# A change to a kernel

A Trainium2 kernel in Tile. Each change is traced through the code before it is run; then its result is given, and at the end why.

## The inputs

From the reference program:

~~~python
D_MODEL = 2048
BATCH = 1
SEQ = 256
DEPTH = 1
PLE_DIM = 256
D_FF = 5632
DIFF_HEADS = 8
DIFF_HEAD_DIM = 64
DIFF_V_DIM = 2 * DIFF_HEAD_DIM
DIFF_WIDTH = DIFF_HEADS * 2 * DIFF_HEAD_DIM
HGRN_HEADS = 8
HGRN_K = 128
HGRN_V = 128
HGRN_WIDTH = HGRN_HEADS * HGRN_K
HGRN_CHUNK = 64
Q_BLOCK = 128
REL_BUCKETS = 32
REL_MAX_DIST = 128
N_IN = 3 * DIFF_WIDTH + 4 * HGRN_WIDTH + 2 * D_MODEL
EPS = 1e-6
kernel_name = "hybrid_diffattn_hgrn2_macaron_block"
_drawn_inputs = setup_inputs
def setup_inputs(seed: int = 0) -> dict:
    key = jax.random.key(seed)
    ks = jax.random.split(key, 32)
    def nrm(k, shape, scale):
        return jax.random.normal(k, shape, jnp.float32) * scale
    def gain(k, shape):
        return 1.0 + 0.1 * jax.random.normal(k, shape, jnp.float32)
    L = DEPTH
    return {
        'x': nrm(ks[0], (BATCH, SEQ, D_MODEL), 1.0),
        'p': nrm(ks[1], (L, BATCH, SEQ, PLE_DIM), 1.0),
        'ffn1_norm': gain(ks[2], (L, D_MODEL)),
        'ffn1_w_gate': nrm(ks[3], (L, D_MODEL, D_FF), D_MODEL ** -0.5),
        'ffn1_w_up': nrm(ks[4], (L, D_MODEL, D_FF), D_MODEL ** -0.5),
        'ffn1_w_down': nrm(ks[5], (L, D_FF, D_MODEL), D_FF ** -0.5),
        'mix_norm': gain(ks[6], (L, D_MODEL)),
        'w_in': nrm(ks[7], (L, D_MODEL, N_IN), D_MODEL ** -0.5),
        'q_norm': gain(ks[8], (L, DIFF_HEAD_DIM)),
        'k_norm': gain(ks[9], (L, DIFF_HEAD_DIM)),
        'lambda_q1': nrm(ks[10], (L, DIFF_HEAD_DIM), 0.1),
        'lambda_k1': nrm(ks[11], (L, DIFF_HEAD_DIM), 0.1),
        'lambda_q2': nrm(ks[12], (L, DIFF_HEAD_DIM), 0.1),
        'lambda_k2': nrm(ks[13], (L, DIFF_HEAD_DIM), 0.1),
        'diff_subln': gain(ks[14], (L, DIFF_V_DIM)),
        'rel_bias': nrm(ks[15], (REL_BUCKETS, DIFF_HEADS), 0.5),
        'hgrn_lb_logits': nrm(ks[16], (L + 1, HGRN_WIDTH), 0.5),
        'hgrn_norm': gain(ks[17], (L, HGRN_V)),
        'w_branch_a': nrm(ks[18], (L, DIFF_WIDTH, D_MODEL), DIFF_WIDTH ** -0.5),
        'w_branch_b': nrm(ks[19], (L, HGRN_WIDTH, D_MODEL), HGRN_WIDTH ** -0.5),
        'w_out': nrm(ks[20], (L, D_MODEL, D_MODEL), D_MODEL ** -0.5),
        'ffn2_norm': gain(ks[21], (L, D_MODEL)),
        'ffn2_w_gate': nrm(ks[22], (L, D_MODEL, D_FF), D_MODEL ** -0.5),
        'ffn2_w_up': nrm(ks[23], (L, D_MODEL, D_FF), D_MODEL ** -0.5),
        'ffn2_w_down': nrm(ks[24], (L, D_FF, D_MODEL), D_FF ** -0.5),
        'ple_gate_norm': gain(ks[25], (L, D_MODEL)),
        'w_ple_gate': nrm(ks[26], (L, D_MODEL, D_MODEL), D_MODEL ** -0.5),
        'w_ple_proj': nrm(ks[27], (L, PLE_DIM, D_MODEL), PLE_DIM ** -0.5),
        'ple_post_norm': gain(ks[28], (L, D_MODEL)),
    }
def setup_inputs(seed=0):
    import zlib
    import numpy as np
    out = dict(_drawn_inputs(seed))
    spreads = {}
    factors = {'lambda_q1': 200.0,
     'hgrn_lb_logits': 3.654,
     'ple_gate_norm': 3.434,
     'lambda_q2': 60.696,
     'lambda_k2': 26.336}
    for name, (base, spread) in spreads.items():
        noise = np.random.default_rng([zlib.crc32(name.encode()), seed]).standard_normal(out[name].shape)
        drawn = base * np.exp(spread * noise) if base else spread * noise
        out[name] = __import__('jax').numpy.asarray(drawn.astype(out[name].dtype))
    for name, factor in factors.items():
        out[name] = (out[name] * factor).astype(out[name].dtype)
    return out
~~~

## The kernel

This version passes the check below. Parts that the changes do not touch are left out, as marked.

~~~python
import math
from contextlib import ExitStack
import numpy as np
import concourse.bass as bass
import concourse.tile as tile
from concourse import mybir
from concourse._compat import with_exitstack
F32 = mybir.dt.float32
F32R = mybir.dt.float32r
BF16 = mybir.dt.bfloat16
I32 = mybir.dt.int32
AF = mybir.ActivationFunctionType
ALU = mybir.AluOpType
AX = mybir.AxisListType
PSUM = bass.MemoryType.PSUM
DRAM = bass.MemoryType.DRAM
P = 128
SEQ = 256
NT = SEQ // P
D = 2048
KD = D // P
DFF = 5632
NH = 8
HD = 64
VD = 128
PLE = 256
NB = 512
HALF = NB // 2
EPS = 1e-6
BUCKETS = 32
MAX_DIST = 128
NEG = -1e30
LAMBDA_INIT = 0.8 - 0.6 * math.exp(-0.3 * 0)
TOEP = 384
LEVELS = [1, 2, 4, 8, 16, 32, 64]
G_FFN1, G_MIX, G_FFN2, G_PLE = range(4)
S_Q, S_K, S_SUB, S_HG = range(4)
AHEAD = 3
WARM = 10
BANK = {"P2": "C11", "P1": "C12", "P7": "C22", "P6": "C12", "P5": "C12", "P4": "C21", "P3": "C12"}
SEVEN = ["P2", "P1", "P7", "P6", "P5", "P4", "P3"]
KS = 4
HALVES = [(0, 12), (12, 22)]
@with_exitstack
def block_kernel(ctx: ExitStack, tc: tile.TileContext, a: dict, out: bass.AP):
    nc = tc.nc
    ctx.enter_context(tc.manual_schedule())
    base = ctx.enter_context(tc.tile_pool(name="base", bufs=1))
    wp = ctx.enter_context(tc.tile_pool(name="wp", bufs=4))
    psA = ctx.enter_context(tc.tile_pool(name="psA", bufs=4, space=PSUM))
    psT = ctx.enter_context(tc.tile_pool(name="psT", bufs=2, space=PSUM))
    psM = ctx.enter_context(tc.tile_pool(name="psM", bufs=2, space=PSUM))
    dr = ctx.enter_context(tc.tile_pool(name="dr", bufs=1, space=DRAM))
    uid = [0]
    def T(pool, shape, tag, dt=F32, **kw):
        uid[0] += 1
        return pool.tile(shape, dt, tag=tag, name=f"{tag}_{uid[0]}", **kw)
    def tcol(tt):
        return slice(tt * P, (tt + 1) * P)
    def ccol(c):
        return slice(c * NB, (c + 1) * NB)
    plan = []
    def add(w, chunks, groups):
        plan.extend((w, c, g) for c in chunks for g in range(groups))
    KG, HG = KD // 2, NH // 2
    MIX = ["q0", "k0", "v0", "q1", "k1", "v1", "i0", "i1", "a0", "f0", "o0", "f1", "o1", "g0", "g1", "a1", "a2", "a3"]
    FIRST = {"q": 0, "k": 2, "v": 4, "o": 6, "f": 8, "i": 10, "g": 12, "a": 14, "b": 18}
    late = set()
    def add_ffn(gu, down):
        for part, (c0, c1) in enumerate(HALVES):
            for c in range(c0, c1, 2):
                first = [(gu, c, g) for g in range(KS // 2, KG)]
                seven = [(gu, c, p) for p in SEVEN]
                second = [(gu, c + 1, g) for g in range(KS // 2, KG)]
                if c == 0:
                    late.update(range(len(plan), len(plan) + 2 * KG))
                    order = first[:AHEAD]
                    for p, g in zip(seven[:3], first[AHEAD:]):
                        order += [p, g]
                    order += seven[3:5] + [second[0], seven[5], second[1], seven[6]] + second[2:]
                else:
                    order = [i for two in zip(seven, first) for i in two] + seven[-1:] + second
                plan.extend(order)
            plan.extend((down, c, g) for c in range(D // NB) for g in range(c0, c1))
    add_ffn("gu1", "down1")
    for m in MIX:
        add("w_in", [FIRST[m[0]] + int(m[1])], KG)
    add("w_a", range(4), HG)
    for c in range(4):
        add("w_in", [FIRST["b"] + c], KG)
        add("w_b", [c], HG)
    add("w_out", range(4), KG)
    add_ffn("gu2", "down2")
    for c in (0, 1):
        add("w_pg", [c], KG)
        add("w_pp", [2 * c, 2 * c + 1], 1)
    add("w_pg", [2, 3], KG)
    at = [0]
    ready = {}
    before_prep = {}
    fpool = [None]
    sraw = {}
    def load_four(w, c):
        r = sraw[w, c] = {}
        for name, cc, g in (("B21", c, 1), ("B22", c + 1, 1), ("B12", c + 1, 0), ("B11", c, 0)):
            r[name] = T(fpool[0], [P, 2, NB], "four", bufs=4)
            nc.sync.dma_start(r[name], a[w][cc, g])
    def prep_seven(n):
        w, c, p = plan[n]
        r = sraw[w, c]
        def halve(src):
            sh = T(fpool[0], [P, 2, NB], "sh", F32R, bufs=2)
            sl = T(fpool[0], [P, 2, NB], "sl", F32R, bufs=2)
            split(sh, sl, src)
            ready[n] = (sh, sl)
        def minus(dst, x, y):
            nc.vector.tensor_tensor(dst, x, y, op=ALU.subtract)
        if p == "P2":
            halve(r["B21"])
            r["T3"] = T(fpool[0], [P, 2, NB], "sum")
            minus(r["T3"], r["B22"], r["B12"])
        elif p == "P1":
            halve(r["B11"])
            minus(r["B12"], r["B12"], r["B11"])
        elif p == "P7":
            halve(r["T3"])
            r["T2"] = T(fpool[0], [P, 2, NB], "sum")
            minus(r["T2"], r["B22"], r["B12"])
        elif p == "P6":
            halve(r["T2"])
        elif p == "P5":
            halve(r["B12"])
            minus(r["T2"], r["B21"], r["T2"])
        elif p == "P4":
            halve(r["T2"])
        else:
            halve(r["B22"])
    def prep(n):
        if n >= len(plan):
            return
        if n in before_prep:
            for do in before_prep[n]:
                do()
        w, c, g = plan[n]
        if g in SEVEN:
            prep_seven(n)
            return
        raw = T(wp, [P, 2, NB], "raw", bufs=5)
        wh = T(wp, [P, 2, NB], "wh", F32R)
        wl = T(wp, [P, 2, NB], "wl", F32R)
        parts = [slice(0, 1), slice(1, 2)] if n == 0 else [slice(0, 2)]
        for ks in parts:
            nc.sync.dma_start(raw[:, ks, :], a[w][c, g][:, ks, :])
        for ks in parts:
            nc.scalar.copy(wh[:, ks, :], raw[:, ks, :])
            nc.vector.tensor_tensor(wl[:, ks, :], raw[:, ks, :], wh[:, ks, :].bitcast(F32), op=ALU.subtract)
        ready[n] = (wh, wl)
    tasks = []
    owed = [False]
    def spawn(task):
        alive = next(task, "end") != "end"
        if owed[0]:
            advance()
        if alive:
            tasks.append(task)
    def advance():
        owed[0] = False
        for t in list(tasks):
            if next(t, "end") == "end":
                tasks.remove(t)
    def drain():
        while tasks:
            advance()
    WHOLE = slice(0, NB)
    def three(dst, hi, lo, wh, wl, first, last, again=False):
        nc.tensor.matmul(dst, hi, wh, start=first, stop=False, skip_group_check=again)
        nc.tensor.matmul(dst, hi, wl, start=False, stop=False, skip_group_check=again)
        nc.tensor.matmul(dst, lo, wh, start=False, stop=last, skip_group_check=again)
    def group(n, act, first, last, dsts):
        AH, AL, k0 = act[:3]
        wh, wl = ready[n]
        for k2 in range(2):
            kt = 2 * plan[n][2] + k2
            for dst, tt, cols in dsts:
                hi, lo = AH[:, kt - k0, tcol(tt)], AL[:, kt - k0, tcol(tt)]
                three(dst, hi, lo, wh[:, k2, cols], wl[:, k2, cols], first and k2 == 0, last and k2 == 1)
    def begin(item):
        n = at[0]
        assert plan[n] == item, (plan[n], item)
        if owed[0]:
            advance()
        for m in (n + AHEAD - 1, n + AHEAD):
            if m < len(plan) and (m < n + AHEAD) == (m in late and plan[m][2] in SEVEN):
                prep(m)
        at[0] += 1
        owed[0] = True
        return n
    def stream(w, c, groups, act, dsts, held=0, g0=0):
        for g in range(g0, g0 + groups - held):
            n = begin((w, c, g))
            group(n, act, g == g0, g == g0 + groups - 1, dsts)
            if g < g0 + groups - 1:
                advance()
    def pair(w, c, act, copies, done):
        banks, opened, left = {}, set(), {}
        for n in range(at[0], at[0] + len(SEVEN) + KG * 2 - KS):
            cc, g = plan[n][1:]
            for b in [BANK[g]] if g in SEVEN else ["C11", "C21"] if cc == c else ["C12", "C22"]:
                left[b] = left.get(b, 0) + 1
        def bank(b):
            if b not in banks:
                banks[b] = T(psA, [P, NB], "acc")
            left[b] -= 1
            first = b not in opened
            opened.add(b)
            return banks[b], first, left[b] == 0
        while left:
            item = plan[at[0]]
            n = begin(item)
            cc, g = item[1:]
            if g in SEVEN:
                dst, first, last = bank(BANK[g])
                ZH, ZL = act[3:]
                wh, wl = ready[n]
                z = int(g[1]) - 1
                for k2 in range(2):
                    three(dst, ZH[:, z, k2, :], ZL[:, z, k2, :], wh[:, k2, :], wl[:, k2, :],
                          first and k2 == 0, (last or g in copies) and k2 == 1, BANK[g] in ("C12", "C22"))
                if g in copies:
                    copies[g](dst)
            else:
                both = [bank(b) for b in (("C11", "C21") if cc == c else ("C12", "C22"))]
                AH, AL, k0 = act[:3]
                wh, wl = ready[n]
                for k2 in range(2):
                    kt = 2 * g + k2
                    for tt, (dst, first, last) in enumerate(both):
                        hi, lo = AH[:, kt - k0, tcol(tt)], AL[:, kt - k0, tcol(tt)]
                        three(dst, hi, lo, wh[:, k2, :], wl[:, k2, :], first and k2 == 0, last and k2 == 1, cc != c)
            for names in (("C11", "C21"), ("C12", "C22")):
                if all(left.get(b) == 0 for b in names):
                    for b in names:
                        del left[b]
                    spawn(done[names](*[banks[b] for b in names]))
                    break
            else:
                advance()
    def product(w, c, groups, act, g0=0):
        acc = [T(psA, [P, NB], "acc") for _ in range(NT)]
        stream(w, c, groups, act, [(acc[tt], tt, WHOLE) for tt in range(NT)], g0=g0)
        return acc
    def last_product(w, c, groups, act):
        dsts = [(T(psA, [P, NB], "acc"), 0, WHOLE)]
        for cols in (slice(0, HALF), slice(HALF, NB)):
            dsts.append((T(psM, [P, NB], "ms")[:, :HALF], 1, cols))
        stream(w, c, groups, act, dsts, AHEAD)
        for d in dsts:
            for i in range(AHEAD):
                group(at[0] + i, act, False, i == AHEAD - 1, [d])
            yield d
    def split(H, L, src, gain=None):
        if gain is None:
            nc.scalar.copy(H, src)
            nc.vector.tensor_tensor(L, src, H.bitcast(F32), op=ALU.subtract)
        else:
            nc.scalar.activation(H, src, AF.Copy, scale=gain)
            nc.vector.scalar_tensor_tensor(L, src, gain, H.bitcast(F32), op0=ALU.mult, op1=ALU.subtract)
    def inv_rms(ss, n, count, tag):
        m = T(base, [P, n], tag + "m", bufs=2)
        nc.vector.tensor_scalar(m, ss, 1.0 / count, EPS, op0=ALU.mult, op1=ALU.add)
        r = T(base, [P, n], tag + "r", bufs=4)
        nc.gpsimd.tensor_tensor(r, m, neghalf[:, :n], op=ALU.pow)
        return r
    def row_rms(ss4):
        ss = T(base, [P, NT], "ss", bufs=2)
        nc.vector.tensor_reduce(ss, ss4, axis=AX.X, op=ALU.add)
        return inv_rms(ss, NT, D, "row")
    def square_sum(dst, src):
        junk = T(base, [P, NB], "junk", bufs=2)
        nc.scalar.activation(junk, src, AF.Square, accum_out=dst)
    def two_k_tiles(src_of, H, L, kt, gain=None):
        tp = T(psT, [P, 2, SEQ], "tp")
        for i in range(2):
            for tt in range(NT):
                nc.tensor.transpose(tp[:, i, tcol(tt)], src_of(tt, kt + i), ident)
        if gain is None:
            split(H[:, kt : kt + 2, :], L[:, kt : kt + 2, :], tp)
        else:
            for i in range(2):
                split(H[:, kt + i, :], L[:, kt + i, :], tp[:, i, :], gain[:, kt + i : kt + i + 1])
    def transposes(src, n=4, order=None):
        tp = T(psT, [P, 4, P], "tp")
        for i in range(n):
            nc.tensor.transpose(tp[:, i, :], src[:, i * P : (i + 1) * P], ident if order is None else order)
        return tp
    def new_act(seven=False):
        Z = len(SEVEN) * 2 * P
        flat = [T(base, [P, Z + (KD - KS) * SEQ], n, F32R) for n in ("AH", "AL")]
        if not seven:
            return (*[f[:, : KD * SEQ].rearrange("p (k n) -> p k n", n=SEQ) for f in flat], 0)
        rest = [f[:, Z:].rearrange("p (k n) -> p k n", n=SEQ) for f in flat]
        return (*rest, KS, *[f[:, :Z].rearrange("p (z k n) -> p z k n", k=2, n=P) for f in flat])
    def seven_inputs(act, lo, hi, only=None):
        A = {"A11": lo[:, :, tcol(0)], "A21": lo[:, :, tcol(1)], "A12": hi[:, :, tcol(0)], "A22": hi[:, :, tcol(1)]}
        def operand(p, src):
            split(act[3][:, int(p[1]) - 1], act[4][:, int(p[1]) - 1], src)
        def combined(p, name, x, y, op):
            A[name] = T(base, [P, 2, P], "comb", bufs=2)
            nc.vector.tensor_tensor(A[name], A[x], A[y], op=op)
            operand(p, A[name])
        operand("P2", A["A12"])
        operand("P1", A["A11"])
        combined("P7", "S3", "A11", "A21", ALU.subtract)
        combined("P5", "S1", "A21", "A22", ALU.add)
        combined("P6", "S2", "S1", "A11", ALU.subtract)
        operand("P4", A["A22"])
        combined("P3", "S4", "A12", "S2", ALU.subtract)
    def scaled_pair(src, gain):
        dst = T(base, [P, 2, SEQ], "junk", bufs=2)
        for i in range(2):
            nc.scalar.activation(dst[:, i, :], src[:, i, :], AF.Copy, scale=gain[:, i : i + 1])
        return dst
    def new_ss4():
        return T(base, [P, NT, 4], "ss4", bufs=2)
    def residual(acc, c, scale, ss4, act, gain, done=None):
        for tt in range(NT):
            nc.vector.scalar_tensor_tensor(
                x[:, tt, ccol(c)], acc[tt], scale, x[:, tt, ccol(c)], op0=ALU.mult, op1=ALU.add
            )
            square_sum(ss4[:, tt, c : c + 1], x[:, tt, ccol(c)])
        yield
        if c == 0 and act[2]:
            both = []
            for k in (0, 2):
                tp = T(psT, [P, 2, SEQ], "tp")
                for i in range(2):
                    for tt in range(NT):
                        nc.tensor.transpose(tp[:, i, tcol(tt)], x[:, tt, (k + i) * P : (k + i + 1) * P], ident)
                both.append(scaled_pair(tp, gain[:, k : k + 2]))
                yield
            seven_inputs(act, *both)
            return
        for k in (0, 2):
            two_k_tiles(
                lambda tt, i: x[:, tt, (i + act[2]) * P : (i + act[2] + 1) * P],
                act[0], act[1], 4 * c + k - act[2], gain[:, act[2] :],
            )
            if k == 0:
                yield
        if done is not None:
            done(row_rms(ss4))
    def residual_part(acc, c, scale):
        for tt in range(NT):
            nc.vector.scalar_tensor_tensor(
                x[:, tt, ccol(c)], acc[tt], scale, x[:, tt, ccol(c)], op0=ALU.mult, op1=ALU.add
            )
        yield
    rs = [None]
    def set_rs(r):
        rs[0] = r
    def ffn(gu, down, act, gain_next):
        with tc.tile_pool(name=gu, bufs=1) as fp:
            fpool[0] = fp
            n0 = plan.index((gu, 0, SEVEN[0]))
            for n in range(n0, len(plan)):
                if plan[n][0] == gu and plan[n][2] == SEVEN[0]:
                    before_prep.setdefault(n - AHEAD if n > n0 else at[0] + AHEAD, []).append(
                        lambda c=plan[n][1]: load_four(gu, c)
                    )
            nact = ss4 = None
            for part, (c0, c1) in enumerate(HALVES):
                count = 2 * (HALVES[0][1] - HALVES[0][0])
                hH = T(fp, [P, count, SEQ], "hH", F32R)
                hL = T(fp, [P, count, SEQ], "hL", F32R)
                def gated(gate, up, tt, s, h):
                    nc.scalar.activation(s, gate, AF.Silu, scale=rs[0][:, tt : tt + 1])
                    nc.vector.scalar_tensor_tensor(h, up, rs[0][:, tt : tt + 1], s, op0=ALU.mult, op1=ALU.mult)
                def turn(h, k):
                    two_k_tiles(lambda tt, kt: h[tt][:, (kt - k) * P : (kt - k + 1) * P], hH, hL, k)
                def one(c):
                    keep = {}
                    def copy(name):
                        def run(acc):
                            keep[name] = T(fp, [P, NB], name, bufs=2 if name in ("p1", "p7") else 1)
                            nc.scalar.copy(keep[name], acc)
                            if name == "u2":
                                nc.vector.tensor_tensor(keep["p7"], keep["p7"], keep["u2"], op=ALU.add)
                        return run
                    def plus(name, acc):
                        nc.vector.tensor_tensor(keep[name], acc, keep[name], op=ALU.add)
                        return keep[name]
                    def left_chunk(c11, c21):
                        o = [plus("p1", c11), plus("p7", c21)]
                        yield
                        while rs[0] is None:
                            yield
                        for tt in range(NT):
                            gated(o[tt][:, :HALF], o[tt][:, HALF:], tt, o[tt][:, :HALF], o[tt][:, HALF:])
                        yield
                        turn([t[:, HALF:] for t in o], 2 * (c - c0))
                    def right_chunk(c12, c22):
                        e = T(fp, [P, NB], "e")
                        if rs[0] is None:
                            nc.scalar.copy(e, c12)
                            c12 = e
                        else:
                            gated(c12[:, :HALF], c12[:, HALF:], 0, e[:, :HALF], e[:, HALF:])
                        o = plus("u4", c22)
                        yield
                        while rs[0] is None:
                            yield
                        if c12 is e:
                            gated(e[:, :HALF], e[:, HALF:], 0, e[:, :HALF], e[:, HALF:])
                        gated(o[:, :HALF], o[:, HALF:], 1, o[:, :HALF], o[:, HALF:])
                        yield
                        yield
                        turn([e[:, HALF:], o[:, HALF:]], 2 * (c - c0) + 2)
                    pair(
                        gu, c, act, {"P1": copy("p1"), "P7": copy("p7"), "P6": copy("u2"), "P5": copy("u4")},
                        {("C11", "C21"): left_chunk, ("C12", "C22"): right_chunk},
                    )
                for c in range(c0, c1, 2):
                    one(c)
                if part:
                    nact = new_act(False)
                    ss4 = new_ss4()
                for c in range(D // NB):
                    acc = product(down, c, c1 - c0, (hH, hL, 2 * c0), c0)
                    if part:
                        spawn(residual(acc, c, 0.5, ss4, nact, gain_next, set_rs if c == 3 else None))
                    else:
                        spawn(residual_part(acc, c, 0.5))
        return nact
    gains = T(base, [P, 4, KD], "gains")
    nc.sync.dma_start(gains, a["gains"])
    neghalf = T(base, [P, 16], "neghalf")
    nc.vector.memset(neghalf, -0.5)
    warm = T(base, [P, NB], "warm", BF16)
    nc.vector.memset(warm, 0.0)
    spin = T(psM, [P, NB], "ms")
    for _ in range(WARM):
        nc.tensor.matmul(spin, warm[:, :P], warm, start=True, stop=True)
    nc.scalar.activation(T(base, [P, 1], "one"), neghalf[:, 0:1], AF.Silu)
    smalls = T(base, [P, 5], "small")
    small, gsub = smalls[:, 0:4], smalls[:, 4:5]
    ident = T(base, [P, P], "ident")
    x = T(base, [P, NT, D], "x")
    ss4 = new_ss4()
    act = new_act(True)
    def load_xT(g):
        xT = T(base, [P, 2, SEQ], "junk", bufs=2)
        nc.sync.dma_start(xT, a["xT"][:, 2 * g : 2 * g + 2, :])
        for i in range(2):
            kt = 2 * g + i
            split(act[0][:, kt - KS, :], act[1][:, kt - KS, :], xT[:, i, :], gains[:, G_FFN1, kt : kt + 1])
    def load_seven():
        both = []
        for g in range(2):
            xT = T(base, [P, 2, SEQ], "junk", bufs=2)
            nc.sync.dma_start(xT, a["xT"][:, 2 * g : 2 * g + 2, :])
            for i in range(2):
                kt = 2 * g + i
                nc.scalar.activation(xT[:, i, :], xT[:, i, :], AF.Copy, scale=gains[:, G_FFN1, kt : kt + 1])
            both.append(xT)
        seven_inputs(act, *both)
    def load_x(tt, c):
        nc.sync.dma_start(x[:, tt, ccol(c)], a["x"][tcol(tt), ccol(c)])
    first_pair = plan.index(("gu1", 2, SEVEN[0]))
    for g in range(KS // 2, KG):
        before_prep[plan.index(("gu1", 0, g))] = [lambda g=g: load_xT(g)]
    before_prep.setdefault(AHEAD, []).insert(0, load_seven)
    for g in range(KG):
        before_prep.setdefault(first_pair - KG + g, []).append(lambda g=g: load_x(*divmod(g, 4)))
    for n in range(AHEAD):
        prep(n)
    nc.scalar.dma_start(ident, a["ident"])
    nc.scalar.dma_start(small, a["small"])
    def first_sums():
        for _ in range(first_pair - KG):
            yield
        for tt in range(NT):
            for c in range(4):
                square_sum(ss4[:, tt, c : c + 1], x[:, tt, ccol(c)])
                yield
        set_rs(row_rms(ss4))
    spawn(first_sums())
    act = ffn("gu1", "down1", act, gains[:, G_MIX])
    mid = ctx.enter_context(ExitStack())
    mp = mid.enter_context(tc.tile_pool(name="mid", bufs=1))
    GA = T(mp, [P, NT, D], "GA")
    V = T(mp, [P, NT, NH * VD], "V")
    yaH = T(mp, [P, NH, SEQ], "yaH", F32R)
    yaL = T(mp, [P, NH, SEQ], "yaL", F32R)
    nc.vector.tensor_scalar(gsub, small[:, S_SUB : S_SUB + 1], 1.0 - LAMBDA_INIT, None, op0=ALU.mult)
    def mix(m):
        return product("w_in", FIRST[m[0]] + int(m[1]), KG, act)
    def rcol(tt):
        return rs[0][:, tt : tt + 1]
    def spread(r, groups, width):
        return r.rearrange("p (g o) -> p g o", o=1).to_broadcast([P, groups, width])
    def copy_scaled(acc, dst, c):
        for tt in range(NT):
            nc.scalar.activation(dst[:, tt, ccol(c)], acc[tt], AF.Copy, scale=rcol(tt))
        yield
    def gate(acc, dst, c):
        for tt in range(NT):
            nc.scalar.activation(dst[:, tt, ccol(c)], acc[tt], AF.Sigmoid, scale=rcol(tt))
        yield
    def branch_input(y, H, L, gain):
        for k in range(0, NH, 2):
            tp = T(psT, [P, 2, SEQ], "tp")
            for i in range(2):
                for tt in range(NT):
                    nc.tensor.transpose(tp[:, i, tcol(tt)], y[:, tt, (k + i) * P : (k + i + 1) * P], ident)
            split(H[:, k : k + 2, :], L[:, k : k + 2, :], tp, gain)
            yield
    with tc.tile_pool(name="att", bufs=1) as ap:
# ... lines 518 to 523 left out
        def make_bias():
# ... lines 525 to 533 left out
            yield
            pv = T(psM, [P, NB], "ms")
            nc.tensor.matmul(pv[:NH, :TOEP], relb, hot, start=True, stop=True)
            vec = T(ap, [NH, TOEP], "hot")
            nc.scalar.copy(vec, pv[:NH, :TOEP])
            toep = dr.tile([NH, TOEP], F32, tag="toep", name="toep")
# ... lines 540 to 547 left out
            nc.vector.scalar_tensor_tensor(
                neglam, lexp[:, 1:2], -LAMBDA_INIT, lexp[:, 0:1], op0=ALU.add, op1=ALU.subtract
            )
            have.add("bias")
        have = set()
        def normed(acc, dst, c, gain, key):
            rr = []
            for tt in range(NT):
# ... lines 556 to 558 left out
                nc.vector.tensor_reduce(ss, sq, axis=AX.X, op=ALU.add)
                rr.append(inv_rms(ss, 8, HD, "qk"))
            yield
            yield
# ... lines 563 to 570 left out
            for tt in range(NT):
                tp = transposes(t[tt].rearrange("p g d -> p (g d)"), order=flip if dst is qT else None)
                nc.scalar.activation(dst[:, 4 * c : 4 * c + 4, tcol(tt)], tp, AF.Copy, scale=gain)
                yield
            have.add(key)
        PARTS = ((0, slice(0, SEQ), slice(0, SEQ)), (1, slice(SEQ, 3 * P), slice(P, SEQ)))
        def head(h, ya):
# ... lines 578 to 581 left out
            for j in range(2):
                hs = slice(j * HD, (j + 1) * HD)
                sp = T(psM, [P, NB], "ms")
                nc.tensor.matmul(sp[:, 0:SEQ], qT[hs, h, P:SEQ], kT[hs, h, :], start=True, stop=True)
                nc.tensor.matmul(sp[:, SEQ : SEQ + P], qT[hs, h, 0:P], kT[hs, h, 0:P], start=True, stop=True)
                sps.append(sp)
            yield
            for j in range(2):
# ... lines 590 to 603 left out
            rl = T(ap, [P, 2], "rl", bufs=2)
            nc.vector.tensor_scalar(rl, rr[:, 1, :], neglam, None, op0=ALU.mult)
            for part, cs, _ in PARTS:
                nc.vector.tensor_scalar(e[:, 1, cs], e[:, 1, cs], rl[:, part : part + 1], None, op0=ALU.mult)
                nc.vector.scalar_tensor_tensor(
                    e[:, 0, cs], e[:, 0, cs], rr[:, 0, part : part + 1], e[:, 1, cs], op0=ALU.mult, op1=ALU.add
# ... lines 610 to 615 left out
            yield
            while f"v{h // 4}" not in have:
                yield
            op = T(psT, [P, 4, P], "tp")
# ... lines 620 to 624 left out
        def attention():
            ya = T(ap, [P, NT, NH * VD], "ya")
            for h in range(NH):
                while not {f"q{h // 4}", f"k{h // 4}", "bias"} <= have:
                    yield
                spawn(head(h, ya))
                for _ in range(4):
                    yield
# ... lines 633 to 647 left out
            yield
            yield from branch_input(ya, yaH, yaL, gsub)
        spawn(make_bias())
        for m in MIX[:9]:
            acc = mix(m)
            c = int(m[1])
            if m[0] in "qk":
                which = "qk".index(m[0])
                spawn(normed(acc, (qT, kT)[which], c, small[:, S_Q + which : S_Q + which + 1], m))
            elif m[0] == "v":
                spawn(copy_scaled(acc, dv, c))
                have.add(m)
                if c == 0:
                    spawn(attention())
            elif m[0] == "i":
                spawn(copy_scaled(acc, V, c))
            else:
                spawn(gate(acc, GA, c))
        acc_f0 = mix("f0")
        drain()
    sgp = mid.enter_context(tc.tile_pool(name="sgp", bufs=1))
    SG = T(sgp, [P, NT, NH * VD], "SG")
    with tc.tile_pool(name="hg", bufs=1) as hp:
        masks = T(hp, [P, len(LEVELS), 64], "masks", I32)
        nc.gpsimd.dma_start(masks, a["masks"])
        lb2 = T(hp, [P, 2, NH], "lb2")
# ... lines 674 to 677 left out
        def lower_bound():
            yield
            nc.vector.tensor_tensor(lmax, lb2[:, 0, :], lb2[:, 1, :], op=ALU.max)
            for r in range(2):
                nc.vector.tensor_tensor(lb2[:, r, :], lb2[:, r, :], lmax, op=ALU.subtract)
            nc.scalar.activation(lb2, lb2, AF.Exp)
            nc.vector.tensor_tensor(lmax, lb2[:, 0, :], lb2[:, 1, :], op=ALU.add)
            nc.vector.reciprocal(lmax, lmax)
            nc.vector.tensor_tensor(lb, lb2[:, 0, :], lmax, op=ALU.mult)
            nc.vector.tensor_scalar(omlb, lb, -1.0, 1.0, op0=ALU.mult, op1=ALU.add)
        def silu(acc, tt, dst):
            nc.scalar.activation(dst, acc[tt], AF.Sigmoid, scale=rcol(tt))
            nc.vector.scalar_tensor_tensor(dst, acc[tt], rcol(tt), dst, op0=ALU.mult, op1=ALU.mult)
        def forget(acc, g, f, k):
            t = [T(hp, [P, NB], "tok", bufs=2) for _ in range(NT)]
# ... lines 693 to 704 left out
        def query(acc, g, q, then):
            t = [T(hp, [P, NB], "tok", bufs=2) for _ in range(NT)]
            for tt in range(NT):
                silu(acc, tt, t[tt])
            yield
            for tt in range(NT):
                nc.scalar.copy(q[:, :, tt, :], transposes(t[tt]))
                yield
            yield from then
        def silu_og(acc, c):
            for tt in range(NT):
                silu(acc, tt, SG[:, tt, ccol(c)])
            yield
        def halves(t, m):
            return t.rearrange("p h t (b u m) -> p (h t b) u m", u=2, m=m)
        def scores(f, k, q, A, off):
            for tt in range(NT):
                dp = T(psM, [P, 4, P], "ms")
                for i in range(4):
                    nc.tensor.matmul(dp[:, i, :], k[:, i, tt, :], q[:, i, tt, :], start=True, stop=True)
# ... lines 725 to 728 left out
            S = T(hp, [P, 4, NT, P], "S")
            nc.vector.memset(S, 1.0)
            for li, m in enumerate(LEVELS):
# ... lines 732 to 735 left out
                if m == 1:
                    km = k
                else:
                    km = T(hp, [P, 4, NT, P], "km")
                    nc.vector.tensor_tensor(km, k, S, op=ALU.mult)
# ... lines 741 to 745 left out
                yield
                lp = T(psM, [P, 4, NT, 64], "ms")
                q4 = qm.rearrange("p b m -> p (b m)").rearrange("p (h t n) -> p h t n", t=NT, n=64)
                for i in range(4):
# ... lines 750 to 760 left out
            yield
            lp = T(psM, [P, 4, P], "ms")
            for i in range(4):
                nc.tensor.matmul(lp[:, i, :], km[:, i, :], qm[:, i, :], start=True, stop=True)
            nc.scalar.copy(off, lp)
        def outputs(A, off, g):
            for tt in range(NT):
                op = T(psM, [P, 4, VD], "ms")
                for i in range(4):
                    vs = slice((4 * g + i) * VD, (4 * g + i + 1) * VD)
# ... lines 771 to 787 left out
        def recurrence(g, f, k, q):
            A = T(hp, [P, 4, NT, P], "A", bufs=2)
            off = T(hp, [P, 4, P], "off", bufs=2)
            yield from scores(f, k, q, A, off)
            scored[g] = (A, off)
            busy[0] = False
        scored = {}
        busy = [False]
        def start_recurrence(g, f, k, q):
            while busy[0]:
                yield
            busy[0] = True
            yield from recurrence(g, f, k, q)
# ... lines 801 to 816 left out
        def finish():
            for g in range(2):
                while g not in scored:
                    yield
                yield from outputs(*scored[g], g)
        spawn(finish())
        def branch_a(acc, c):
            for tt in range(NT):
                nc.vector.tensor_tensor(GA[:, tt, ccol(c)], GA[:, tt, ccol(c)], acc[tt], op=ALU.mult)
            yield
# ... lines 827 to 830 left out
    with tc.tile_pool(name="mrg", bufs=1) as gp:
# ... lines 832 to 836 left out
        def gate_b(acc):
            for tt in range(NT):
                nc.scalar.activation(gb[tt], acc[tt], AF.Sigmoid, scale=rcol(tt))
            yield
        def branch_b(acc, c):
            for tt in range(NT):
                nc.vector.tensor_tensor(gb[tt], gb[tt], acc[tt], op=ALU.mult)
                nc.vector.tensor_tensor(GA[:, tt, ccol(c)], GA[:, tt, ccol(c)], gb[tt], op=ALU.add)
            yield
            for k in (0, 2):
                two_k_tiles(lambda tt, kt: GA[:, tt, kt * P : (kt + 1) * P], mH, mL, 4 * c + k)
                if k == 0:
                    yield
# ... lines 850 to 855 left out
        ss4 = new_ss4()
# ... lines 857 to 861 left out
    with tc.tile_pool(name="ple", bufs=1) as pp:
# ... lines 863 to 870 left out
        def split_p():
            yield
            split(*pact[:2], pT)
        def embed(acc, c):
            for tt in range(NT):
                square_sum(pss[:, tt, c : c + 1], acc[tt])
                nc.vector.tensor_tensor(pg[:, tt, ccol(c)], acc[tt], gpost[:, ccol(c)], op=ALU.mult)
            if c == 3:
                r = row_rms(pss)
                yield
                yield
                for tt in range(NT):
                    nc.vector.tensor_scalar(pg[:, tt, :], pg[:, tt, :], r[:, tt : tt + 1], None, op0=ALU.mult)
                pr[0] = r
            yield
        def finish_chunk(dsts, c, queue):
            o = []
            for acc, tt, cols in dsts:
                o.append(T(pp, [P, NB], "o", bufs=4)[:, : cols.stop - cols.start])
                nc.scalar.activation(o[-1], acc, AF.Sigmoid, scale=rcol(tt))
            while pr[0] is None:
                yield
            for t, (_, tt, cols) in zip(o, dsts):
                xs = slice(c * NB + cols.start, c * NB + cols.stop)
                nc.vector.tensor_tensor(t, t, pg[:, tt, xs], op=ALU.mult)
                nc.vector.tensor_tensor(t, t, x[:, tt, xs], op=ALU.add)
                queue.dma_start(out[tcol(tt), xs], t)
        def gate_chunk(c):
            acc = product("w_pg", c, KG, act)
            spawn(finish_chunk([(acc[tt], tt, WHOLE) for tt in range(NT)], c, nc.gpsimd))
# ... lines 901 to 909 left out
def _blocks(w):
    k, n = w.shape
    return np.ascontiguousarray(w.reshape(k // (2 * P), 2, P, n // NB, NB).transpose(3, 0, 2, 1, 4))
def _gate_up(gate, up):
    k, n = gate.shape
    both = np.stack([gate.reshape(k, n // HALF, HALF), up.reshape(k, n // HALF, HALF)], axis=2)
    return _blocks(both.reshape(k, 2 * n))
def _feature_major(w):
    n, m = w.shape
    return np.ascontiguousarray(w.reshape(n // P, P, m).transpose(1, 0, 2))
def _buckets(dist):
    n = np.maximum(dist, 0)
    exact = BUCKETS // 2
    nf = np.maximum(n, 1).astype(np.float32)
    large = exact + (
        np.log(nf / np.float32(exact)) / np.float32(math.log(MAX_DIST / exact)) * np.float32(BUCKETS - exact)
    ).astype(np.int32)
    return np.where(n < exact, n, np.minimum(large, BUCKETS - 1))
def _constants():
    j = np.arange(TOEP)
    dist = SEQ - 1 - j
    hot = np.zeros((BUCKETS + 1, TOEP), np.float32)
    ok = dist >= 0
    hot[_buckets(dist)[ok], j[ok]] = 1.0
    hot[BUCKETS, ~ok] = NEG
    s = np.arange(P)[:, None]
    t = np.arange(64)[None, :]
    masks = np.stack([(s // (2 * m) == t // m) & (s % (2 * m) < m) for m in LEVELS], axis=1).astype(np.int32)
    return hot, masks
def _layout(v):
# ... lines 940 to 944 left out
    small = np.stack(
        [np.tile(v["q_norm"][0], 2), np.tile(v["k_norm"][0], 2), v["diff_subln"][0], v["hgrn_norm"][0]], axis=1
# ... lines 947 to 972 left out
def build(arrays):
    import concourse.bacc as bacc
    nc = bacc.Bacc("TRN2", target_bir_lowering=False, num_devices=1, dynamic_dma_scratch_size=4096)
    aps = {
        n: nc.dram_tensor(f"in_{n}", w.shape, mybir.dt.from_np(w.dtype), kind="ExternalInput").ap()
        for n, w in arrays.items()
    }
    out = nc.dram_tensor("out_y", (SEQ, D), F32, kind="ExternalOutput").ap()
    with tile.TileContext(nc) as tc:
        block_kernel(tc, aps, out)
    return nc
def kernel(**inputs):
    from concourse.bass_utils import run_bass_kernel_spmd
    arrays = _layout(inputs)
    nc = build(arrays)
    r = run_bass_kernel_spmd(nc, [{f"in_{n}": w for n, w in arrays.items()}], core_ids=[0])
    return r.results[0]["out_y"].reshape(1, SEQ, D)
~~~

## The check

Each version is built for the chip and then run in the instruction-level simulator with its race detector on. The run must end, and the outputs must be finite and agree with the reference within bounds. A version can fail by a data race, a semaphore race, a deadlock, NaN or inf, wrong values, a read of memory that it has not written, or a refusal by the build. The simulator fills memory that was never written with NaN and refuses most reads of bytes that still belong to an earlier tile. Tile gives a tile its slot at its first write; tiles of one tag take their slots in the order in which the code first writes them, while other ready work may be reordered; a deadlock over slots is found when the kernel is built. The race detector takes semaphore waits and drains, with what follows from them, as order. Queue order serves between TensorE's matmuls and transposes, except in the row-tile case below; on another engine it does not order a compute instruction's write after an earlier compute instruction's read, whatever the distance. It also counts as data races, when nothing orders them, two engines on one PSUM bank and 32-partition quadrant, reads included; two matmuls from different row tiles of one tiling mode into one bank and quadrant; and two Pool instructions in which different Q7 cores both read or both write the same 16 partitions, the cores being counted from each operand's start partition. A wait on an engine's compute instruction covers its earlier compute instructions. Most reads of SBUF or PSUM bytes last written under another tensor's name are refused, padding included.

## Change 1, to the kernel above

~~~diff
--- before.py
+++ after.py
@@ -38,6 +38,9 @@
 AHEAD = 3
 WARM = 10
 BANK = {"P2": "C11", "P1": "C12", "P7": "C22", "P6": "C12", "P5": "C12", "P4": "C21", "P3": "C12"}
+SEVEN_LATE = ["P7", "P1", "P6", "P5", "P2", "P4", "P3"]
+LEADS = {0: 5, 2: 3, 4: 2, 6: 1}
+APART = {**BANK, "P1": "U", "P6": "U", "P5": "U"}
 SEVEN = ["P2", "P1", "P7", "P6", "P5", "P4", "P3"]
 KS = 4
 HALVES = [(0, 12), (12, 22)]
@@ -65,22 +68,18 @@
     KG, HG = KD // 2, NH // 2
     MIX = ["q0", "k0", "v0", "q1", "k1", "v1", "i0", "i1", "a0", "f0", "o0", "f1", "o1", "g0", "g1", "a1", "a2", "a3"]
     FIRST = {"q": 0, "k": 2, "v": 4, "o": 6, "f": 8, "i": 10, "g": 12, "a": 14, "b": 18}
-    late = set()
     def add_ffn(gu, down):
         for part, (c0, c1) in enumerate(HALVES):
             for c in range(c0, c1, 2):
                 first = [(gu, c, g) for g in range(KS // 2, KG)]
-                seven = [(gu, c, p) for p in SEVEN]
                 second = [(gu, c + 1, g) for g in range(KS // 2, KG)]
-                if c == 0:
-                    late.update(range(len(plan), len(plan) + 2 * KG))
-                    order = first[:AHEAD]
-                    for p, g in zip(seven[:3], first[AHEAD:]):
-                        order += [p, g]
-                    order += seven[3:5] + [second[0], seven[5], second[1], seven[6]] + second[2:]
-                else:
-                    order = [i for two in zip(seven, first) for i in two] + seven[-1:] + second
-                plan.extend(order)
+                lead = LEADS.get(c, 0)
+                seven = [(gu, c, p) for p in (SEVEN_LATE if lead else SEVEN)]
+                plain = first + second
+                order = plain[:lead]
+                for p, g in zip(seven, plain[lead:]):
+                    order += [p, g]
+                plan.extend(order + plain[lead + len(seven) :])
             plan.extend((down, c, g) for c in range(D // NB) for g in range(c0, c1))
     add_ffn("gu1", "down1")
     for m in MIX:
@@ -101,8 +100,9 @@
     fpool = [None]
     sraw = {}
     def load_four(w, c):
-        r = sraw[w, c] = {}
-        for name, cc, g in (("B21", c, 1), ("B22", c + 1, 1), ("B12", c + 1, 0), ("B11", c, 0)):
+        r = sraw[w, c] = {"done": set()}
+        four = (("B22", c + 1, 1), ("B12", c + 1, 0), ("B11", c, 0), ("B21", c, 1))
+        for name, cc, g in four if LEADS.get(c, 0) else four[-1:] + four[:-1]:
             r[name] = T(fpool[0], [P, 2, NB], "four", bufs=4)
             nc.sync.dma_start(r[name], a[w][cc, g])
     def prep_seven(n):
@@ -115,17 +115,16 @@
             ready[n] = (sh, sl)
         def minus(dst, x, y):
             nc.vector.tensor_tensor(dst, x, y, op=ALU.subtract)
+        if "T3" not in r:
+            r["T3"] = T(fpool[0], [P, 2, NB], "sum")
+            minus(r["T3"], r["B22"], r["B12"])
         if p == "P2":
             halve(r["B21"])
-            r["T3"] = T(fpool[0], [P, 2, NB], "sum")
-            minus(r["T3"], r["B22"], r["B12"])
         elif p == "P1":
             halve(r["B11"])
             minus(r["B12"], r["B12"], r["B11"])
         elif p == "P7":
             halve(r["T3"])
-            r["T2"] = T(fpool[0], [P, 2, NB], "sum")
-            minus(r["T2"], r["B22"], r["B12"])
         elif p == "P6":
             halve(r["T2"])
         elif p == "P5":
@@ -135,6 +134,10 @@
             halve(r["T2"])
         else:
             halve(r["B22"])
+        r["done"].add(p)
+        if "T2" not in r and {"P1", "P7"} <= r["done"]:
+            r["T2"] = T(fpool[0], [P, 2, NB], "sum")
+            minus(r["T2"], r["B22"], r["B12"])
     def prep(n):
         if n >= len(plan):
             return
@@ -189,9 +192,7 @@
         assert plan[n] == item, (plan[n], item)
         if owed[0]:
             advance()
-        for m in (n + AHEAD - 1, n + AHEAD):
-            if m < len(plan) and (m < n + AHEAD) == (m in late and plan[m][2] in SEVEN):
-                prep(m)
+        prep(n + AHEAD)
         at[0] += 1
         owed[0] = True
         return n
@@ -201,31 +202,33 @@
             group(n, act, g == g0, g == g0 + groups - 1, dsts)
             if g < g0 + groups - 1:
                 advance()
-    def pair(w, c, act, copies, done):
+    def pair(w, c, act, copies, done, bank_of):
         banks, opened, left = {}, set(), {}
+        home = {"U": (psM, "ms")}
         for n in range(at[0], at[0] + len(SEVEN) + KG * 2 - KS):
             cc, g = plan[n][1:]
-            for b in [BANK[g]] if g in SEVEN else ["C11", "C21"] if cc == c else ["C12", "C22"]:
+            for b in [bank_of[g]] if g in SEVEN else ["C11", "C21"] if cc == c else ["C12", "C22"]:
                 left[b] = left.get(b, 0) + 1
         def bank(b):
             if b not in banks:
-                banks[b] = T(psA, [P, NB], "acc")
+                pool, tag = home.get(b, (psA, "acc"))
+                banks[b] = T(pool, [P, NB], tag)
             left[b] -= 1
             first = b not in opened
             opened.add(b)
             return banks[b], first, left[b] == 0
-        while left:
+        while any(b in left for b in ("C11", "C12")):
             item = plan[at[0]]
             n = begin(item)
             cc, g = item[1:]
             if g in SEVEN:
-                dst, first, last = bank(BANK[g])
+                dst, first, last = bank(bank_of[g])
                 ZH, ZL = act[3:]
                 wh, wl = ready[n]
                 z = int(g[1]) - 1
                 for k2 in range(2):
                     three(dst, ZH[:, z, k2, :], ZL[:, z, k2, :], wh[:, k2, :], wl[:, k2, :],
-                          first and k2 == 0, (last or g in copies) and k2 == 1, BANK[g] in ("C12", "C22"))
+                          first and k2 == 0, (last or g in copies) and k2 == 1, bank_of[g] in ("C12", "C22", "U"))
                 if g in copies:
                     copies[g](dst)
             else:
@@ -308,15 +311,17 @@
             A[name] = T(base, [P, 2, P], "comb", bufs=2)
             nc.vector.tensor_tensor(A[name], A[x], A[y], op=op)
             operand(p, A[name])
-        operand("P2", A["A12"])
+        combined("P7", "S3", "A11", "A21", ALU.subtract)
         operand("P1", A["A11"])
-        combined("P7", "S3", "A11", "A21", ALU.subtract)
+        yield
         combined("P5", "S1", "A21", "A22", ALU.add)
         combined("P6", "S2", "S1", "A11", ALU.subtract)
+        yield
+        operand("P2", A["A12"])
+        combined("P3", "S4", "A12", "S2", ALU.subtract)
         operand("P4", A["A22"])
-        combined("P3", "S4", "A12", "S2", ALU.subtract)
     def scaled_pair(src, gain):
-        dst = T(base, [P, 2, SEQ], "junk", bufs=2)
+        dst = T(base, [P, 2, SEQ], "xs", bufs=2)
         for i in range(2):
             nc.scalar.activation(dst[:, i, :], src[:, i, :], AF.Copy, scale=gain[:, i : i + 1])
         return dst
@@ -338,7 +343,7 @@
                         nc.tensor.transpose(tp[:, i, tcol(tt)], x[:, tt, (k + i) * P : (k + i + 1) * P], ident)
                 both.append(scaled_pair(tp, gain[:, k : k + 2]))
                 yield
-            seven_inputs(act, *both)
+            yield from seven_inputs(act, *both)
             return
         for k in (0, 2):
             two_k_tiles(
@@ -361,12 +366,10 @@
     def ffn(gu, down, act, gain_next):
         with tc.tile_pool(name=gu, bufs=1) as fp:
             fpool[0] = fp
-            n0 = plan.index((gu, 0, SEVEN[0]))
-            for n in range(n0, len(plan)):
-                if plan[n][0] == gu and plan[n][2] == SEVEN[0]:
-                    before_prep.setdefault(n - AHEAD if n > n0 else at[0] + AHEAD, []).append(
-                        lambda c=plan[n][1]: load_four(gu, c)
-                    )
+            for n in range(at[0], len(plan)):
+                w, c, g = plan[n]
+                if w == gu and g == (SEVEN_LATE if LEADS.get(c, 0) else SEVEN)[0]:
+                    before_prep.setdefault(n - 3 if c else n - 1, []).append(lambda c=c: load_four(gu, c))
             nact = ss4 = None
             for part, (c0, c1) in enumerate(HALVES):
                 count = 2 * (HALVES[0][1] - HALVES[0][0])
@@ -400,7 +403,10 @@
                         turn([t[:, HALF:] for t in o], 2 * (c - c0))
                     def right_chunk(c12, c22):
                         e = T(fp, [P, NB], "e")
-                        if rs[0] is None:
+                        if c == 0:
+                            nc.vector.tensor_tensor(e, c12, keep["u4"], op=ALU.add)
+                            c12 = e
+                        elif rs[0] is None:
                             nc.scalar.copy(e, c12)
                             c12 = e
                         else:
@@ -418,6 +424,7 @@
                     pair(
                         gu, c, act, {"P1": copy("p1"), "P7": copy("p7"), "P6": copy("u2"), "P5": copy("u4")},
                         {("C11", "C21"): left_chunk, ("C12", "C22"): right_chunk},
+                        APART if c == 0 else BANK,
                     )
                 for c in range(c0, c1, 2):
                     one(c)
@@ -456,33 +463,36 @@
     def load_seven():
         both = []
         for g in range(2):
-            xT = T(base, [P, 2, SEQ], "junk", bufs=2)
+            xT = T(base, [P, 2, SEQ], "xs", bufs=2)
             nc.sync.dma_start(xT, a["xT"][:, 2 * g : 2 * g + 2, :])
             for i in range(2):
                 kt = 2 * g + i
                 nc.scalar.activation(xT[:, i, :], xT[:, i, :], AF.Copy, scale=gains[:, G_FFN1, kt : kt + 1])
             both.append(xT)
-        seven_inputs(act, *both)
+            yield
+        yield from seven_inputs(act, *both)
     def load_x(tt, c):
         nc.sync.dma_start(x[:, tt, ccol(c)], a["x"][tcol(tt), ccol(c)])
-    first_pair = plan.index(("gu1", 2, SEVEN[0]))
     for g in range(KS // 2, KG):
         before_prep[plan.index(("gu1", 0, g))] = [lambda g=g: load_xT(g)]
-    before_prep.setdefault(AHEAD, []).insert(0, load_seven)
     for g in range(KG):
-        before_prep.setdefault(first_pair - KG + g, []).append(lambda g=g: load_x(*divmod(g, 4)))
+        before_prep.setdefault(KG - 1 + g, []).append(lambda g=g: load_x(*divmod(g, 4)))
     for n in range(AHEAD):
         prep(n)
     nc.scalar.dma_start(ident, a["ident"])
     nc.scalar.dma_start(small, a["small"])
     def first_sums():
-        for _ in range(first_pair - KG):
+        for _ in range(KG + 1):
             yield
         for tt in range(NT):
             for c in range(4):
                 square_sum(ss4[:, tt, c : c + 1], x[:, tt, ccol(c)])
                 yield
-        set_rs(row_rms(ss4))
+        r = row_rms(ss4)
+        yield
+        yield
+        set_rs(r)
+    spawn(load_seven())
     spawn(first_sums())
     act = ffn("gu1", "down1", act, gains[:, G_MIX])
     mid = ctx.enter_context(ExitStack())
~~~

### Trace

1. The diff, in order.
 - Constants: `SEVEN_LATE`, `LEADS`, `APART` (P1, P6, P5 go to bank name "U").
 - `add_ffn`: new plan order; `late` removed.
 - `load_four`: DMA order into tag "four" (4 slots); a `done` set.
 - `prep_seven`: T3 on the first call, T2 once P1 and P7 are done; tag "sum", one slot.
 - `begin`: always `prep(n + AHEAD)`.
 - `pair`: `bank_of`; "U" lives in psM, tag "ms".
 - `seven_inputs`: reordered, now a generator. `scaled_pair` and `load_seven` use a new tag "xs".
 - `ffn`: `load_four` hooks; `right_chunk` adds u4 when c == 0.
 - Head of the kernel: `load_x` hooks and `first_sums` timing; `load_seven` becomes a task.

2. Plan order. `plain` has 12 items (g2..g7 twice). For c=0, lead 5:
 - 0-4: first g2..g6; 5 P7; 6 first g7; 7 P1; 8 second g2; 9 P6; 10 second g3; 11 P5.
 - 12 second g4; 13 P2; 14 second g5; 15 P4; 16 second g6; 17 P3; 18 second g7.
 That is 19 items, and `pair` counts 7+16-4 = 19. For c=2: three firsts, P7 f P1 f P6 f P5 s P2 s P4 s P3 s s s, also 19. With lead 0 the order equals the old `else` branch, item for item.

3. Is a seven-operand prepared before its data is loaded? For c=0 the hook is at n-1 = 4, run in `prep(4)` at `begin(1)`; P7's `prep(5)` comes at `begin(2)`. `fpool[0]` is already set. Index 4 already holds `load_xT(6)`; `setdefault(...).append` keeps it. For gu2, `ffn` starts with preps n0..n0+2 done, so the hook at n0+4 is still ahead. For c=2 (start 19, P7 at 22) the hook is at 19, after the last seven-operand prep of pair 0 (17). c=4: hook 37 after 34; c=6: 55 after 52; c=8: 73 after 70. The "four" slots are therefore reused only after all their readers were issued.

4. `prep_seven`, late order.
 - P7: T3 = B22-B12, halved.
 - P1: B11 halved, B12 becomes B12-B11; `{"P1", "P7"} <= r["done"]` then gives T2 = B22-B12 with the new B12, as before.
 - P6 halves T2; P5 halves B12 and sets T2 = B21-T2; P2 halves B21; P4 halves T2; P3 halves B22.
 T3's last reader precedes T2's first write in the single "sum" slot. In the old order T3 is still made before P1 changes B12, and T2 after P7. Values agree in both orders.

5. Could "sh", "sl", "wh" or "wl" deadlock without the `late` delay? Sevens are two apart. `prep(m)` runs at `begin(m-3)`, when the seven two uses back, at m-4, has issued its matmuls; two slots are enough. Plain weights live at n..n+3 at most, four slots. "raw" has five and is freed by already issued splits.

6. Are the Z operands written before P7 at item 5? `spawn(load_seven())` runs the first `xs` load. After item 0 the second loads; after item 1 P7 and P1; after item 2 P5 and P6; after item 3 P2, P3, P4. First reads are at 5, 7, 9, 11, 13, 15, 17. "comb" has two slots: S3, S1, S2 over S3, S4 over S1; S1's readers (P5 split, S2) precede S4. For gu2 the c=0 residual ends about six advances after its spawn, well inside the next eight-item product; the second "xs" tile stays live until then.

7. PSUM. Banks: psA 4, psT 2, psM 2; still eight. For c=0, P7 starts C22 at 5 and is copied before second g2 at 8, so p7 holds P7 alone. U: P1 starts it and is copied to p1; P6 adds, u2 copied and added to p7; P5 adds, u4 copied. C12 is started by second g2 at 8, in its own bank, so the `first_mm` clearing of a whole bank, which the Trainium skill's PSUM page describes, touches no other group. C12 then lacks P1+P6+P5; `tensor_tensor(e, c12, keep["u4"], op=ALU.add)` restores it, before `plus("u4", c22)` overwrites u4. That write-after-read on VectorE is one Tile tracks. One input only comes from PSUM, which is legal.

8. Does BANK still work for c=2, 4, 6, where P1, P6 and P5 accumulate in C12? Lead 3 places P5 just before the first second-column item, and leads 2 and 1 earlier. u4 is thus copied before any second-column product enters C12, and p7 before any enters C22. Correct.

9. Loop end and stop flags. C11 and C21 each count 7; P2 at 13 and P4 at 15 close them, spawning `left_chunk`. C12 and C22 close at 18. U's zero stays in `left`, and the new `while any(...)` ignores it. Reopened groups, U included, carry `skip_group_check`.

10. Norm timing. `load_x` g is issued at `begin(4+g)`; its sum runs after item 8+g. `row_rms` comes after 16, `set_rs` after 18. `left_chunk` waits and is gated after 18, since `first_sums` stands ahead in `tasks`; turned after 19. `right_chunk` writes e after 18 with rs still None, then gates after 19 through `c12 is e`, and turns after 21. The next u4 write is at 28, the next e at 37, and p7's second slot is taken at 22. Acc slots: C11/C21 are released after 15 and needed at 19; C12/C22 after 18, needed at 22. No release lies later in program order than the instruction waiting for it.

11. "xs" adds 2 x 2048 = 4096 B.
 - base: AH and AL 2 x 19456 = 38912, x 16384, junk 4096, xs 4096, comb 2048, warm 1024, ident 512, gains 256, small tiles about 1216: 68544.
 - wp: 5 x 4096 + 8 x 4096 = 53248.
 - gu1: four 16384, sh and sl 16384, sum 4096, hH and hL 49152, p1 and p7 8192, u2, u4, e 6144: 100352.
 - Sum: 222144.
 The Trainium skill gives 224 KiB = 229376 B; less the 4096 B of `dynamic_dma_scratch_size` leaves 225280, so about 3 KiB stays. The page's 16 KiB reservation cannot apply here: without xs the sum is 218048, above 208 KiB, in a version that built. The att and hg totals rest partly on lines left out.

12. Weighing. No wrong value, ordering fault or slot cycle was found. The riskiest new access is the split of U4 from C12 for c=0, closed by the add into e ahead of `plus("u4", c22)`. The remaining doubt is 4 KiB of space in pools not fully printed. The forecast is a pass.

Verdict before the run: it passes the check (chance of passing: 82 in 100).

### Result

The version passed the check. It also gave the right result on a Trainium2 chip.

## Why change 1 passed

A near version deadlocked:

~~~text
DeadlockException: Deadlock detected!
Tile four_93_446 (needed by I-447, InstDMACopy from kernel.py::106) is waiting for a slot of tag 'four' of pool 'gu1' (bufs=4); all of that tag's slots are held by four_38_203, four_90_440, four_91_442, four_92_444.
If the tiles on a line above must be live at the same time, raise bufs= for their tag or give some of them another tag.
  line 988, in kernel: nc = build(arrays)
  line 982, in build: with tile.TileContext(nc) as tc:
~~~

From that version to this one (the hunks that bear on the fault; 9 others are left out):

~~~diff
--- before.py
+++ after.py
@@ -39,6 +39,7 @@
 WARM = 10
 BANK = {"P2": "C11", "P1": "C12", "P7": "C22", "P6": "C12", "P5": "C12", "P4": "C21", "P3": "C12"}
-SEVEN_LAST = ["P1", "P7", "P6", "P5", "P2", "P4", "P3"]
-APART = {**BANK, "P1": "U", "P7": "V", "P6": "U", "P5": "U"}
+SEVEN_LATE = ["P7", "P1", "P6", "P5", "P2", "P4", "P3"]
+LEADS = {0: 5, 2: 3, 4: 2, 6: 1}
+APART = {**BANK, "P1": "U", "P6": "U", "P5": "U"}
 SEVEN = ["P2", "P1", "P7", "P6", "P5", "P4", "P3"]
 KS = 4
@@ -72,12 +73,12 @@
             for c in range(c0, c1, 2):
                 first = [(gu, c, g) for g in range(KS // 2, KG)]
-                seven = [(gu, c, p) for p in SEVEN]
                 second = [(gu, c + 1, g) for g in range(KS // 2, KG)]
-                if c == 0:
-                    seven = [(gu, c, p) for p in SEVEN_LAST]
-                    order = first + [i for two in zip(seven, second) for i in two] + seven[-1:]
-                else:
-                    order = [i for two in zip(seven, first) for i in two] + seven[-1:] + second
-                plan.extend(order)
+                lead = LEADS.get(c, 0)
+                seven = [(gu, c, p) for p in (SEVEN_LATE if lead else SEVEN)]
+                plain = first + second
+                order = plain[:lead]
+                for p, g in zip(seven, plain[lead:]):
+                    order += [p, g]
+                plan.extend(order + plain[lead + len(seven) :])
             plan.extend((down, c, g) for c in range(D // NB) for g in range(c0, c1))
     add_ffn("gu1", "down1")
@@ -100,7 +101,7 @@
     sraw = {}
     def load_four(w, c):
-        r = sraw[w, c] = {}
-        four = (("B11", c, 0), ("B22", c + 1, 1), ("B12", c + 1, 0), ("B21", c, 1))
-        for name, cc, g in four if c == 0 else four[::-1]:
+        r = sraw[w, c] = {"done": set()}
+        four = (("B22", c + 1, 1), ("B12", c + 1, 0), ("B11", c, 0), ("B21", c, 1))
+        for name, cc, g in four if LEADS.get(c, 0) else four[-1:] + four[:-1]:
             r[name] = T(fpool[0], [P, 2, NB], "four", bufs=4)
             nc.sync.dma_start(r[name], a[w][cc, g])
@@ -364,5 +369,5 @@
             for n in range(at[0], len(plan)):
                 w, c, g = plan[n]
-                if w == gu and g == (SEVEN if c else SEVEN_LAST)[0]:
+                if w == gu and g == (SEVEN_LATE if LEADS.get(c, 0) else SEVEN)[0]:
                     before_prep.setdefault(n - 3 if c else n - 1, []).append(lambda c=c: load_four(gu, c))
             nact = ss4 = None
~~~

The easiest place to break was the reuse of tag "four" between pairs. `load_four` takes all four slots again, and a slot is freed only after the last `halve` or `minus` that reads it. The rule is in the code and the message: a tile waits for a slot whose holder must be finished first, and here that holder's last read is written later.

In the near version c=0 ended with `seven[-1:]`. P3, which does `halve(r["B22"])`, sat at 18; P2 of c=2 followed at 19. The hook `n - 3` therefore fell on `prep(16)`, before `prep(18)`. Reading B11, B12 and B21 was already done by then, so three new tiles got slots and the fourth waited on the old B22, likely four_38_203. The message fits: four_90_440, four_91_442 and four_92_444 are held and four_93_446 waits.

In this version P3 is at 17, and `LEADS` puts three plain items before the P7 of c=2, at 22. The same `n - 3` gives 19, after `prep(17)`. Later pairs keep the margin: hook 37 after P3 at 34, 55 after 52, 73 after 70.

The trace in hindsight. The forecast was right. Step 3 decided it: it set each `load_four` hook beside the last seven-operand prep and found 19 after 17, 37 after 34, 55 after 52 and 73 after 70, which recount correctly. Step 12 named the U4 add as riskiest; the near version broke at the "four" slots instead.

Step 6 is false in "about six advances after its spawn": the yields of `residual` and `seven_inputs` make five advances after the spawn, so it still ends inside the eight items. That count also rests on the left-out spawn for `w_out`.

The result settles step 11's open doubt about 4 KiB in pools not fully printed, since the version built, and the values of the U4 route.

To carry over. When work items are reordered under a prefetch hook that is placed a fixed distance ahead and takes all slots of a tag, check for each hook that the last read of every tile still holding a slot of that tag is written before the hook runs.
